# A change to a kernel

A Trainium2 kernel in Tile. Each change is traced through the code before it is run; then its result is given, and at the end why.

## The inputs

From the reference program:

~~~python
D_MODEL = 4096
BATCH = 1
SEQ = 256
DEPTH = 1
MIX_WIDTH = D_MODEL
ML_HEADS = 8
ML_DV = MIX_WIDTH // 2 // ML_HEADS
ML_DQK = ML_DV // 2
ML_WIDTH = ML_HEADS * ML_DV
ML_QK_WIDTH = ML_HEADS * ML_DQK
ML_CHUNK = 64
ML_CONV = 4
NSA_HEADS = 16
NSA_HD = (MIX_WIDTH - ML_WIDTH) // NSA_HEADS
NSA_GROUPS = 4
NSA_HPG = NSA_HEADS // NSA_GROUPS
NSA_WIDTH = NSA_HEADS * NSA_HD
NSA_KV_WIDTH = NSA_GROUPS * NSA_HD
CMP_STRIDE = 16
CMP_LEN = 2 * CMP_STRIDE
CMP_HIDDEN = 2 * NSA_HD
SEL_LEN = 64
SEL_TOPK = 16
SEL_QBLOCK = 64
WIN = 512
WIN_QBLOCK = 128
N_BRANCH = 3
REL_BUCKETS = 32
REL_MAX_DIST = 128
PLE_DIM = 256
EPS = 1e-6
NEG_INF = -1e30
FORCE_SCORE = 1e4
IN_SPLITS = (ML_QK_WIDTH, ML_QK_WIDTH, ML_WIDTH, ML_WIDTH, ML_WIDTH, ML_HEADS, ML_HEADS,
             NSA_WIDTH, NSA_KV_WIDTH, NSA_KV_WIDTH, NSA_KV_WIDTH, NSA_KV_WIDTH,
             NSA_KV_WIDTH, NSA_KV_WIDTH, NSA_HEADS * N_BRANCH, NSA_WIDTH)
IN_WIDTH = sum(IN_SPLITS)
_drawn_inputs = setup_inputs
def setup_inputs(seed: int = 0) -> dict:
    key = jax.random.key(seed)
    ks = jax.random.split(key, 20)
    L = DEPTH
    def nrm(k, shape, s):
        return s * jax.random.normal(k, shape, jnp.float32)
    return {
        'x': nrm(ks[0], (BATCH, SEQ, D_MODEL), 1.0),
        'p': nrm(ks[1], (DEPTH, BATCH, SEQ, PLE_DIM), 1.0),
        'norm_w': 1.0 + nrm(ks[2], (L, D_MODEL), 0.05),
        'w_in': nrm(ks[3], (L, D_MODEL, IN_WIDTH), D_MODEL ** -0.5),
        'ml_conv_w': nrm(ks[4], (L, ML_CONV, 2 * ML_QK_WIDTH), ML_CONV ** -0.5),
        'ml_i_bias': nrm(ks[5], (L, ML_HEADS), 0.1),
        'ml_f_bias': 3.0 + nrm(ks[6], (L, ML_HEADS), 0.5),
        'ml_head_norm_w': 1.0 + nrm(ks[7], (L, ML_HEADS, ML_DV), 0.05),
        'nsa_q_norm_w': 1.0 + nrm(ks[8], (L, NSA_HD), 0.05),
        'nsa_k_norm_w': 1.0 + nrm(ks[9], (L, N_BRANCH, NSA_HD), 0.05),
        'cmp_pe_k': nrm(ks[10], (L, CMP_LEN, NSA_HD), 0.1),
        'cmp_pe_v': nrm(ks[11], (L, CMP_LEN, NSA_HD), 0.1),
        'cmp_k_w1': nrm(ks[12], (L, CMP_LEN * NSA_HD, CMP_HIDDEN), (CMP_LEN * NSA_HD) ** -0.5),
        'cmp_k_w2': nrm(ks[13], (L, CMP_HIDDEN, NSA_HD), CMP_HIDDEN ** -0.5),
        'cmp_v_w1': nrm(ks[14], (L, CMP_LEN * NSA_HD, CMP_HIDDEN), (CMP_LEN * NSA_HD) ** -0.5),
        'cmp_v_w2': nrm(ks[15], (L, CMP_HIDDEN, NSA_HD), CMP_HIDDEN ** -0.5),
        'rel_bias': nrm(ks[16], (REL_BUCKETS, NSA_HEADS), 0.5),
        'w_out': nrm(ks[17], (L, MIX_WIDTH, D_MODEL), MIX_WIDTH ** -0.5),
        'ple_proj': nrm(ks[18], (L, PLE_DIM, D_MODEL), PLE_DIM ** -0.5),
        'ple_gate': nrm(ks[19], (L, D_MODEL, D_MODEL), D_MODEL ** -0.5),
    }
def setup_inputs(seed=0):
    import zlib
    import numpy as np
    out = dict(_drawn_inputs(seed))
    spreads = {}
    factors = {'ml_i_bias': 64.0,
     'ml_head_norm_w': 5.669,
     'nsa_q_norm_w': 8.0,
     'nsa_k_norm_w': 8.0,
     'cmp_pe_k': 8.0,
     'cmp_pe_v': 5.381,
     'rel_bias': 6.063}
    for name, (base, spread) in spreads.items():
        noise = np.random.default_rng([zlib.crc32(name.encode()), seed]).standard_normal(out[name].shape)
        drawn = base * np.exp(spread * noise) if base else spread * noise
        out[name] = __import__('jax').numpy.asarray(drawn.astype(out[name].dtype))
    for name, factor in factors.items():
        out[name] = (out[name] * factor).astype(out[name].dtype)
    return out
~~~

## The kernel

This version passes the check below. Parts that the changes do not touch are left out, as marked.

~~~python
from collections import deque
from contextlib import ExitStack
import numpy as np
import concourse.bass as bass
import concourse.tile as tile
from concourse import mybir
from concourse._compat import with_exitstack
from concourse.masks import make_identity
F32 = mybir.dt.float32
F32R = mybir.dt.float32r
AF = mybir.ActivationFunctionType
OP = mybir.AluOpType
AX = mybir.AxisListType
S = 256
D = 4096
EPS = 1e-6
NEG = -1e30
NCMP = 15
HD = 128
COLS = {"kc": 10256, "vc": 10768, "ks": 11280, "vs": 11792, "kw": 12304, "vw": 12816}
COLS.update({f"nq{i}": 8208 + 512 * i for i in range(4)})
COLS.update({f"mq{i}": 512 * i for i in range(2)})
COLS.update({f"mk{i}": 1024 + 512 * i for i in range(2)})
COLS.update({f"mv{i}": 2048 + 512 * i for i in range(4)})
GATES = [("nz", 0), ("nz", 1), ("mz", 0), ("mo", 0), ("mz", 1), ("mo", 1)]
GATE0 = {"nz": 13376, "mz": 6144, "mo": 4096}
EARLY = {-9: ("vs", "vw"), -8: ("mv0", "mv1"), -7: ("ks", "kw"), -10: ("nq1", "nq0")}
ORDER = ["kc", "vc", "small", -9, -8, -7, -10, "nq2", "nq3", "mq0", "mk0", "mq1", "mk1", "mv2", "mv3"]
WIDE = [n for n in ORDER if n != "small" and n not in EARLY]
LOOK = 3
XN = (16, 19, 22, 25)
RAWB = 6
HALVES = slice(0, 256), slice(256, 512)
def cols(m, j):
    return m[:, :, 256 * j:256 * j + 256]
def stream(m, j, c=slice(0, 512)):
    return m[:, :, 256 * j + c.start // 2:256 * j + c.stop // 2].rearrange("p h b -> p b h")
MIXED = (3, 5, 7, 9, 11, 13)
LATE = (7, 9, 11)
MORE = 1
def _plan(head, mixed, between, tail):
    p = [("C", k) for k in head]
    for m, k in zip(mixed, between):
        ms = m if isinstance(m, tuple) else (m,)
        p += [("a", x) for x in ms] + [("C", k)] + [("c", x) for x in ms]
    return p + [("C", k) for k in tail]
PROJ = [("p", 0), ("p", 1)]
FULL = _plan((0,), (3, 5, 7, (9, 11), 13, 1), (2, 4, 6, 8, 10, 12), (14, 15))
SIX = _plan((0, 1), MIXED, (2, 4, 6, 8, 10, 12), (14, 15))
TWICE = (3, (5, 7), 9, 11, (13, 1))
SHIFT = _plan((0,), TWICE, (2, 4, 6, 8, 10), (12, 14, 15))
PLANS = {g: FULL for g in (-5, -4, -3, -2, 1, 2)}
PLANS[-9] = PLANS[-7] = SIX
PLANS[-8] = _plan((0, 1, 2, 3), (5, 7, 9, 11, 13), (4, 6, 8, 10, 12), (14, 15))
CMP_AT = range(1, 8, 2)
PLANS[-10] = _plan((0, 1, 2, 3, 4, 5), (7, 9, 11, 13), (6, 8, 10, 12), (14, 15))
PLANS[-6] = _plan((0, 1, 2, 3, 4, 5), (7, 9, 11, 13), (6, 8, 10, 12), (14, 15))
PLANS[-1] = PLANS[3] = SHIFT
PLANS[0] = _plan((0, 1, 2, 3, 4, 5, 6), (7, 9, (11, 13)), (8, 10, 12), (14, 15))
PLANS[4] = PLANS[0][:7] + PROJ + PLANS[0][7:]
PLANS.update({g: _plan((0,), (), (), ()) + PROJ + _plan((2,), TWICE, (4, 6, 8, 10, 12), (14, 15)) for g in (5, 6)})
PLANS[7] = _plan((0,), (), (), ()) + PROJ + _plan((1,), MIXED, (2, 4, 6, 8, 10, 12), (14, 15))
class Acc:
    def __init__(self, n):
        self.n, self.i, self.t = n, 0, None
@with_exitstack
def hymba_block(ctx: ExitStack, tc: tile.TileContext, a, out: bass.AP):
    nc = tc.nc
    MM = nc.tensor.matmul
    cp = ctx.enter_context(tc.tile_pool(name="consts", bufs=1))
    sm_ = ctx.enter_context(tc.tile_pool(name="smalls", bufs=1))
    wk = ctx.enter_context(tc.tile_pool(name="work", bufs=1))
    psp = ctx.enter_context(tc.tile_pool(name="psum", bufs=1, space=bass.MemoryType.PSUM))
    drp = ctx.enter_context(tc.tile_pool(name="dram", bufs=1, space=bass.MemoryType.DRAM))
    ctx.enter_context(tc.manual_schedule())
    def bank(bset, i, shape):
        if bset:
            return side(i, shape)
        return psp.tile(shape, F32, tag=f"mm{i // 2}", name=f"mm{i // 2}", bufs=2)
    def main(i, shape):
        return psp.tile(shape, F32, tag=f"mm{i}", name=f"mm{i}", bufs=2)
    def side(i, shape):
        return psp.tile(shape, F32, tag=f"sd{i}", name=f"sd{i}")
    def utile(shape):
        return wk.tile(shape, F32, tag="u", name="u", bufs=3)
    def sqtile(shape):
        return wk.tile(shape, F32, tag="sq", name="sq")
    def stile(shape):
        return wk.tile(shape, F32, tag="s", name="s", bufs=3)
    def pttile(shape):
        return wk.tile(shape, F32, tag="pt", name="pt", bufs=2)
    def small(shape, tag, bufs=2):
        return sm_.tile(shape, F32, tag=tag, name=tag, bufs=bufs)
    tables = deque()
    def const(name, shape):
        t = cp.tile(shape, F32, name=name + "_c")
        tables.append(lambda: nc.sync.dma_start(t, a[name]))
        return t
    pad = sm_.tile([128, 16], F32, name="pad")
    nw = cp.tile([128, 32], F32, name="nw")
# ... lines 101 to 104 left out
    oh = wk.tile([33, 912], F32R, tag="sq", name="oh")
    nc.gpsimd.dma_start(oh[:, 0:864], a["onehot"])
    warm = utile([128, 512])
    nc.vector.memset(warm, 0.0)
    nc.scalar.activation(pad[:, 0:1], warm[:, 1:2], AF.Copy)
    wps = side(3, [128, 512])
    for n in (512, 512, 128):
        MM(wps[:, 0:n], warm[:, 128:256], warm[:, 0:n], start=True, stop=True)
    idn = cp.tile([128, 128], F32, name="idn")
    make_identity(nc, idn)
    epst = cp.tile([128, 1], F32, name="epst")
# ... lines 116 to 125 left out
    w2 = wk.tile([128, 4, 128], F32, tag="w2", name="w2")
    tables.append(lambda: nc.sync.dma_start(w2, a["w2"]))
    rt = cp.tile([128, 2], F32, name="rt")
    cw = cp.tile([128, 3], F32, name="cw")
    biasc = cp.tile([128, 23, 16], F32, name="biasc")
    nc.gpsimd.memset(biasc[:, 15:23], NEG)
    gi = cp.tile([128, 2, 64], F32, name="gi")
    sg = cp.tile([128, 2, 48], F32, name="sg")
    kct = cp.tile([128, 4, 32], F32, name="kct")
    nc.gpsimd.memset(kct, 0.0)
    hmask = cp.tile([128, 4], F32, name="hmask")
# ... lines 137 to 139 left out
    mrow = cp.tile([8, 256], F32, name="mrow")
    gt = cp.tile([128, 3, 8], F32, name="gt")
    em = cp.tile([128, 2, 8], F32, name="em")
    hss = cp.tile([128, 2, 8], F32, name="hss")
    rr = cp.tile([128, 2, 8], F32, name="rr")
    mrow_d = drp.tile([8, 256], F32, name="mrow_d")
    rext_d = drp.tile([16, 384], F32, name="rext_d")
    fifo, urgent, third = deque(), deque(), deque()
    behind = deque()
    done = set()
    def step(queues=None):
        for queue in queues or (urgent, fifo, third):
            if queues is None and queue is fifo and fifo:
                step([third])
            while queue:
                try:
                    next(queue[0])
                    return True
                except StopIteration:
                    queue.popleft()
        return False
    def require(flag):
        n = 0
        while flag not in done:
            n += 1
            assert step() and n < 10000, flag
    def rsqrt(dst, src, n):
        nc.scalar.activation(dst, src, AF.Sqrt, scale=1.0 / n, bias=epst[0:dst.shape[0]])
        nc.vector.reciprocal(dst, dst)
    def scaled(dst, ps, t, eng):
        if eng:
            nc.scalar.activation(dst, ps, AF.Copy, scale=rt[:, t:t + 1])
        else:
            nc.vector.tensor_scalar(dst, ps, rt[:, t:t + 1], None, op0=OP.mult)
# ... lines 174 to 190 left out
    relr = oh[:, 864:896]
    p0 = side(0, [16, 384])
    p1 = side(1, [128, 15, 32])
    def split_rel():
        nc.vector.tensor_copy(relr[:, 0:16], rel33)
        nc.vector.tensor_sub(relr[:, 16:32], rel33, relr[:, 0:16])
    def bias_products():
        for i in range(2):
            MM(p0, relr[:, 16 * i:16 * i + 16], oh[:, 0:384], start=(i == 0), stop=(i == 1))
        for c in range(15):
            i0 = 384 + 128 - 16 * c - 31 + 255
            MM(p1[:, c, :], oh[:, i0:i0 + 128], relr, start=True, stop=True)
    def t_tables():
        rext = stile([16, 384])
        nc.vector.tensor_copy(rext, p0)
        nc.gpsimd.dma_start(rext_d, rext)
        nc.scalar.activation(biasc[:, 0:15], p1[:, :, 0:16], AF.Copy)
        nc.vector.tensor_add(biasc[:, 0:15], p1[:, :, 16:32], biasc[:, 0:15])
        yield
    def evac_u(ps, flag):
        u = utile([128, 2, 512])
        scaled(u[:, 0], ps[0], 0, True)
        scaled(u[:, 1], ps[1], 1, False)
        done.add(flag)
        return u
    def transposed(u, t, of=side):
        p = of(t, [128, 4, 128])
        for i in range(4):
            nc.tensor.transpose(p[:, i, :], u[:, t, i * 128:(i + 1) * 128], idn)
        return p
    held = {}
    def t_c(ps, flag, kv):
        u = evac_u(ps, flag)
        yield
        yield
        ct = wk.tile([128, 4, 256], F32, tag="qt", name="ct", bufs=2)
        held[f"c{kv}"] = ct
        pp = [transposed(u, 0), transposed(u, 1)]
        yield
        nc.scalar.activation(ct[:, :, 0:128], pp[0], AF.Copy)
        nc.vector.tensor_copy(ct[:, :, 128:256], pp[1])
        done.add(f"tc{kv}")
        yield
    xq = [None] * 4
    def t_xp():
        for q in range(4):
            if q % 2 == 0:
                held["xq"] = wk.tile([128, 2, 8, 120], F32, tag=f"nat{q // 2}", name="xq")
# ... lines 239 to 248 left out
    def t_move():
        for kp in (3, 5):
            new = mixed_tiles(kp)
            for to, t in zip(new, cb[kp]):
                nc.scalar.activation(to, t, AF.Copy)
                yield
            cb[kp] = new
        done.add("moved")
    def t_small_evac(ps, flag, st):
        nc.vector.tensor_copy(st, ps[0][:, 0:256])
        done.add(flag)
        yield
    def t_small(st):
        while "own-9" not in done:
            yield
        p = main(0, [128, 2, 64])
        for t in range(2):
            MM(p[:, t, :], st[:, t * 128:(t + 1) * 128], fold, start=True, stop=True)
# ... lines 267 to 271 left out
        yield
        p = main(0, [8, 2, 256])
        for t in range(2):
            for k in range(2):
                nc.tensor.transpose(p[:, k, t * 128:(t + 1) * 128], gi[:, t, 8 * k:8 * k + 8], idn)
        yield
        rows = sqtile([8, 4, 256])
        ones = stile([8, 128])
        nc.gpsimd.memset(ones, 1.0)
# ... lines 281 to 305 left out
        yield
        p = main(0, [128, 5, 8])
        for i, src in enumerate((li[:, 0:128], gx, li[:, 128:256], ft[:, 0:128], ft[:, 128:256])):
            nc.tensor.transpose(p[:, i, :], src, idn[0:8, 0:8])
        yield
        nc.vector.tensor_copy(gt, p[:, 0:3, :])
        nc.scalar.activation(em, p[:, 3:5, :], AF.Exp, scale=-1.0)
        done.add("small")
        yield
    def normed(u, alloc=sqtile):
        sq = alloc([128, 8, 128])
        v = u.rearrange("p t (h d) -> p (t h) d", d=128)
        nc.scalar.activation(sq, v, AF.Square)
        yield
        ss = small([128, 8], "ss8")
        nc.vector.tensor_reduce(ss, sq, axis=AX.X, op=OP.add)
        yield
        nc.scalar.activation(ss, ss, AF.Sqrt, scale=1.0 / HD, bias=epst)
        yield
        nc.vector.reciprocal(ss, ss)
        nc.vector.tensor_tensor(v, v, ss[:, :, None].to_broadcast([128, 8, 128]), op=OP.mult)
        yield
    def t_k(u, br):
        if br == 0:
            for i, n in enumerate(("kh", "kl")):
                held[n] = wk.tile([128, 4, 2, 256], F32R, tag=f"nat{i}", name=n)
        kh, kl = held["kh"], held["kl"]
        yield from normed(u, utile if br else sqtile)
        pp = [transposed(u, 0, main), transposed(u, 1, main)]
        yield
        c = cw[:, br + 1:br + 2]
        for t in range(2):
            r = slice(t * 128, (t + 1) * 128)
            nc.scalar.activation(kh[:, :, br, r], pp[t], AF.Copy, scale=c)
            nc.vector.scalar_tensor_tensor(kl[:, :, br, r], pp[t], c, kh[:, :, br, r], op0=OP.mult, op1=OP.subtract)
        done.add(f"k{br}")
        yield
    def together(*gens):
        under_way = []
        gens = deque(gens)
        while gens or under_way:
            if gens:
                under_way.append(gens.popleft())
            under_way = [x for x in under_way if next(x, x) is not x]
            yield
    def t_cmp1(ps):
        hs = held["hs"] = pttile([128, 256])
        for kv in range(2):
            r = slice(64 * kv, 64 * kv + 60)
            nc.scalar.activation(hs[r], ps[r], AF.Silu)
        done.add("cmp1")
        yield
    def t_cmp2():
        hs = held["hs"]
        hp = wk.tile([128, 2, 4, 128], F32, tag="qt", name="hp", bufs=2)
        nc.gpsimd.memset(hp, 0.0)
        yield
        pp = [main(0, [128, 2, 60]), main(1, [128, 2, 60])]
        for kv in range(2):
            r = slice(64 * kv, 64 * kv + 60)
            for c in range(2):
                nc.tensor.transpose(pp[kv][:, c, :], hs[r, c * 128:(c + 1) * 128], idn[r, r])
        yield
        hk = stile([128, 2, 60])
        nc.vector.tensor_copy(hk, pp[0])
        for h in range(4):
            for c in range(2):
                nc.vector.tensor_copy(hp[:, c, :, 32 * h:32 * h + NCMP],
                                      pp[1][:, c, :].rearrange("p (g b) -> p g b", b=NCMP))
            if h % 2:
                yield
        pk = main(0, [60, 128])
        pv = main(1, [128, 4, 128])
        for c in range(2):
            MM(pk, hk[:, c, :], w2[:, c, :], start=(c == 0), stop=(c == 1))
        for g in range(4):
            for c in range(2):
                MM(pv[:, g, :], hp[:, c, g, :], w2[:, 2 + c, :], start=(c == 0), stop=(c == 1))
        yield
        ss = small([128, 1], "ss1")
        kn = stile([60, 128])
        nc.scalar.activation(kn, pk, AF.Square, accum_out=ss[0:60])
        vh, vl = held["vcmp"] = [wk.tile([128, 4, 128], F32R, tag=tag, name=n)
                                 for n, tag in (("vh", "vcmp"), ("vl", "w2"))]
        nc.scalar.activation(vh, pv, AF.Copy)
        nc.vector.tensor_sub(vl, pv, vh)
        yield
        rsqrt(ss[0:60], ss[0:60], HD)
        kn = stile([60, 128])
        nc.scalar.activation(kn, pk, AF.Copy, scale=ss[0:60, 0:1])
        yield
        p = main(1, [128, 60])
        nc.tensor.transpose(p, kn, idn[0:60, 0:60])
        yield
        nc.vector.tensor_scalar(kct[:, :, 0:NCMP], p.rearrange("p (g b) -> p g b", b=NCMP), cw[:, 0:1], None, op0=OP.mult)
        done.add("cmp")
        yield
    unread = deque()
    def t_evac(ps, flag):
        held[flag] = evac_u(ps, flag)
        unread.append(flag)
        yield
    def t_norm(flag, g):
        while g and f"bd{g - 1}" not in done:
            yield
        yield from normed(held[flag])
        done.add(f"n{flag}")
    def t_nq(flag, g):
        while f"n{flag}" not in done:
            yield
        u = held.pop(flag)
        pp = [transposed(u, 0), transposed(u, 1)]
        unread.remove(flag)
        yield
        qh, ql = (wk.tile([128, 4, 256], F32R, tag="qt", name=n, bufs=2) for n in ("qh", "ql"))
        qt = sqtile([128, 4, 256])
        for t in range(2):
            r = slice(t * 128, (t + 1) * 128)
            nc.scalar.activation(qh[:, :, r], pp[t], AF.Copy)
            nc.vector.tensor_sub(ql[:, :, r], pp[t], qh[:, :, r])
        yield
        nc.scalar.activation(qt[:, :, 0:128], pp[0], AF.Copy)
        nc.vector.tensor_copy(qt[:, :, 128:256], pp[1])
        tb = {}
        def load_tb(h):
            tb[h] = wk.tile([128, 256], F32, tag="tb", name="tb", bufs=4)
            nc.gpsimd.dma_start(tb[h], bass.AP(tensor=rext_d.tensor,
                                               offset=rext_d.offset + (4 * g + h) * 384 + 1,
                                               ap=[[1, 128], [1, 256]]))
# ... lines 435 to 437 left out
        while "cmp" not in done:
            yield
        pt_ = side(1, [128, 256])
        for h in range(4):
            MM(pt_[32 * h:32 * h + 32], kct[:, g, :], qt[:, h, :], start=True, stop=True)
# ... lines 443 to 445 left out
        bd = wk.tile([128, 2, 4, 128], F32R, tag="sq", name="bd")
# ... lines 447 to 451 left out
        yield
        pc = side(2, [128, 2, 4, 32])
        for t in range(2):
            nc.tensor.transpose(pc[:, t].rearrange("p h c -> p (h c)"), ct[:, t * 128:(t + 1) * 128], idn)
# ... lines 456 to 466 left out
        def cmp_exp():
            nc.scalar.activation(scv, scv, AF.Exp)
        def cmp_scale():
            sm = small([128, 8], "sm8")
            nc.vector.tensor_reduce(sm, scv, axis=AX.X, op=OP.add)
            nc.vector.reciprocal(sm, sm)
            nc.vector.tensor_tensor(sm.rearrange("p (t h) -> p t h", t=2), sm.rearrange("p (t h) -> p t h", t=2),
                                    sg4[:, :, 4 * g:4 * g + 4, 0], op=OP.mult)
            nc.vector.tensor_tensor(scv, scv, sm[:, :, None].to_broadcast([128, 8, NCMP]), op=OP.mult)
            for t in range(2):
                nc.vector.tensor_tensor(scv[:, 4 * t:4 * t + 4], scv[:, 4 * t:4 * t + 4],
                                        mask01[:, t, None, :].to_broadcast([128, 4, NCMP]), op=OP.mult)
        def cmp_trans():
            pp = psd["c"] = side(3, [128, 2, 128])
            for t in range(2):
                nc.tensor.transpose(pp[:, t, :], sc[:, 4 * t:4 * t + 4, :].rearrange("p h c -> p (h c)"), idn)
        def cmp_values(pct):
            for t in range(2):
                for i, j in ((0, 0), (1, 0), (0, 1)):
                    MM(o[t].rearrange("p h d -> p (h d)"), pct[i][:, t, :], bd[:, j].rearrange("p h d -> p (h d)"),
                       start=(i, j) == (0, 0), stop=False)
        o = [side(2, [128, 4, 128]), side(3, [128, 4, 128])]
        kh, kl, v = held["kh"], held["kl"], held["v"]
        units = [(h, t) for h in range(4) for t in range(2)]
        sb, mx, sums, ptb, psd = {}, {}, {}, {}, {}
        def scores(i):
            h, t = units[i]
            n = 128 * (t + 1)
            psd[i] = side(0, [128, n, 2])
            r = slice(t * 128, (t + 1) * 128)
            k2, kl2 = (m[:, g, :, 0:n].rearrange("p b s -> p s b") for m in (kh, kl))
            MM(psd[i], qh[:, h, r], k2, start=True, stop=False)
            MM(psd[i], ql[:, h, r], k2, start=False, stop=False)
            MM(psd[i], qh[:, h, r], kl2, start=False, stop=True)
            if t == 0 and h + 2 < 4:
                load_tb(h + 2)
        def bias_max(i):
            h, t = units[i]
            n = 128 * (t + 1)
            sb[i] = stile([128, 2, n])
            bias = tb[h][:, n - 1::-1] if n == 256 else tb[h][:, 127::-1]
            nc.vector.tensor_tensor(sb[i], psd[i].rearrange("p s b -> p b s"), bias[:, None, :].to_broadcast([128, 2, n]), op=OP.add)
            mx[i] = small([128, 2], "mx2", 3)
            nc.vector.tensor_reduce(mx[i], sb[i], axis=AX.X, op=OP.max, negate=True)
        def expo(i):
            sums[i] = small([128, 2], "sm2", 3)
            for b in range(2):
                nc.scalar.activation(sb[i][:, b], sb[i][:, b], AF.Exp, bias=mx[i][:, b:b + 1],
                                     accum_out=sums[i][:, b:b + 1])
        def coef(i):
            h, t = units[i]
            nc.vector.reciprocal(sums[i], sums[i])
            nc.vector.tensor_mul(sums[i], sums[i], sg4[:, t, 4 * g + h, 1:3])
        def scale(i):
            for b in range(2):
                nc.scalar.activation(sb[i][:, b], sb[i][:, b], AF.Copy, scale=sums[i][:, b:b + 1])
        def trans(i):
            h, t = units[i]
            psd[i] = side(1, [128, 2, t + 1, 128])
            for b in range(2):
                for s in range(t + 1):
                    nc.tensor.transpose(psd[i][:, b, s, :], sb[i][:, b, s * 128:(s + 1) * 128], idn)
        def copy_pt(i):
            h, t = units[i]
            ptb[i] = pttile([128, 2, t + 1, 128])
            nc.vector.tensor_copy(ptb[i], psd[i])
        def pv(i):
            h, t = units[i]
            for b in range(2):
                for s in range(t + 1):
                    MM(o[t][:, h, :], ptb[i][:, b, s, :], v[:, s, b, g * 128:(g + 1) * 128],
                       start=False, stop=(i == 6 + t and b == 1 and s == t))
        def at(f, i):
            if 0 <= i < 8:
                f(i)
        for i in range(12):
# ... lines 543 to 554 left out
            elif i == 2:
                pct = [sm_.tile([128, 2, 128], F32R, tag="pct", name="pct", bufs=1),
                       wk.tile([128, 2, 128], F32R, tag="tb", name="pcl", bufs=4)]
# ... lines 558 to 566 left out
        if g % 2 == 0:
            nat[2 + g // 2] = wk.tile([128, 2, 1024], F32, tag=f"nat{2 + g // 2}", name=f"y{2 + g // 2}")
# ... lines 569 to 573 left out
    def t_mqk(flag, k, j):
        u = held.pop(flag)
        pp = [transposed(u, 0), transposed(u, 1)]
# ... lines 577 to 591 left out
        r = wk.tile([128, 4, 256], F32, tag="qt", name="mqk", bufs=2)
# ... lines 593 to 595 left out
    def new_mv(i):
        mv = wk.tile([128, 2080], F32, tag="ab"[i], name="mv")
        held[f"mv{i}"] = mv[:, 0:2056].rearrange("p (t h d) -> p t h d", t=2, h=4)
        nc.gpsimd.memset(held[f"mv{i}"][:, :, :, 256:257], 1.0)
    def t_mv(ps, flag, j):
        if j == 2:
            new_mv(1)
        for t in range(2):
            scaled(held["mv1"][:, t, 2 * (j % 2):2 * (j % 2) + 2, 0:256],
                   ps[t].rearrange("p (h d) -> p h d", d=256), t, t == 0)
        done.add(flag)
        yield
    def t_mlstm(j):
# ... lines 609 to 612 left out
        def load_m(hl):
            mbs[hl] = wk.tile([128, 2, 128], F32, tag="tb", name="mb", bufs=4)
            nc.gpsimd.dma_start(mbs[hl], bass.AP(tensor=mrow_d.tensor, offset=mrow_d.offset + (4 * j + hl) * 256,
                                                 ap=[[0, 128], [1, 256]]))
        for hl in range(2):
            load_m(hl)
        y = nat[j] = wk.tile([128, 2, 1024], F32, tag=f"nat{j}", name=f"y{j}")
        yield
        st = [{} for _ in range(4)]
        def scores(hl):
            ps = st[hl]["ps"] = side(hl % 2, [128, 3, 128])
            MM(ps[:, 0:2, :].rearrange("p a b -> p (a b)"), k[:, hl, 0:128], q[:, hl, :], start=True, stop=True)
            MM(ps[:, 2, :], k[:, hl, 128:256], q[:, hl, 128:256], start=True, stop=True)
        def decay(hl):
            h, mb = 4 * j + hl, mbs.pop(hl)
            if hl + 2 < 4:
                load_m(hl + 2)
            w = st[hl]["w"] = stile([128, 3, 128])
            tm = st[hl]["tm"] = stile([128, 2, 128])
            nc.vector.tensor_tensor(tm, mb, future[:, None, :].to_broadcast([128, 2, 128]), op=OP.add)
            nc.scalar.activation(w[:, 1], mb[:, 1], AF.Exp, bias=gt[:, 1, h:h + 1], scale=-1.0)
        def decay2(hl):
            h, w, tm = 4 * j + hl, st[hl]["w"], st[hl]["tm"]
            nc.scalar.activation(w[:, 0], tm[:, 0], AF.Exp, bias=gt[:, 0, h:h + 1], scale=-1.0)
            nc.scalar.activation(w[:, 2], tm[:, 1], AF.Exp, bias=gt[:, 2, h:h + 1], scale=-1.0)
        def weigh(hl):
            sc = st[hl]["sc"] = pttile([128, 3, 128])
            nc.vector.scalar_tensor_tensor(sc, st[hl]["ps"], 128 ** -0.5, st[hl]["w"], op0=OP.mult, op1=OP.mult)
        def values(hl):
            sc = st[hl]["sc"]
            n = st[hl]["n"] = [side(2, [128, 257]), side(3, [128, 257])]
            MM(n[0], sc[:, 0], v[:, 0, hl, :], start=True, stop=True)
            MM(n[1], sc[:, 1], v[:, 0, hl, :], start=True, stop=False)
            MM(n[1], sc[:, 2], v[:, 1, hl, :], start=False, stop=True)
# ... lines 647 to 673 left out
    def new_stat(c):
        sh[c] = wk.tile([128, 4, 256], F32R, tag=f"sh{c}", name=f"sh{c}")
        sl[c] = wk.tile([128, 4, 256], F32R, tag=f"sl{c}", name=f"sl{c}")
    cb = {}
    def mixed_tiles(kp, tag="b"):
        if tag == "e":
            if kp in (3, 7, 11):
                held["cb"] = wk.tile([128, 2, 2, 4, 128], F32R, tag={3: "a", 7: "nat2", 11: "nat3"}[kp], name="cb")
            t = held["cb"][:, int(kp in (5, 9, 13))]
            return t[:, 0], t[:, 1]
        if tag == "t":
            return [[wk.tile([128, 2, 128], F32R, tag="tb", name="cb", bufs=4) for _ in range(2)] for _ in range(2)]
        if kp == MORE:
            t = wk.tile([128, 2, 4, 128], F32R, tag="a" if tag == "b" else "b", name="cb")
        elif kp in (3, 5):
            t = wk.tile([128, 2, 4, 128], F32R, tag="qt", name="cb", bufs=2)
        elif kp == 7:
            t = wk.tile([128, 2, 4, 128], F32R, tag="sq", name="cb")
        elif kp == 13:
            return [wk.tile([128, 4, 128], F32R, tag="pt", name="cb", bufs=2) for _ in range(2)]
        else:
            if kp == 9:
                held["cb"] = wk.tile([128, 2, 2, 4, 128], F32R, tag=tag, name="cb")
            t = held["cb"][:, int(kp == 11)]
        return t[:, 0], t[:, 1]
    def runs(t, v):
        return [(t[i], v[:, 2 * i:2 * i + 2]) for i in range(2)] if isinstance(t, list) else [(t, v)]
# ... lines 701 to 721 left out
    def t_late():
        while "ml0" not in done:
            yield
        yield from t_mix(LATE[1:], "x", "a")
    def t_stat(chunks, weighted, bset=1, pace=2, pause=0):
        def chunk(c, col0, gate, flag):
            src, o = nat[col0 // 1024], col0 % 1024
# ... lines 729 to 788 left out
            done.add(flag + "m")
        under_way, waiting = deque(), deque(chunks)
        while under_way or waiting:
            for _ in range(len(under_way)):
                g = under_way.popleft()
                if next(g, g) is not g:
                    under_way.append(g)
            if waiting and pause <= 0 and waiting[0][2] in done:
                g = chunk(*waiting.popleft())
                next(g)
                under_way.append(g)
                pause = pace - (pace > 1 and len(waiting) % 2)
            pause -= 1
            yield
    units = []
    def gemm_unit(src, mm, pre=None, post=None, kind="wide"):
        units.append(dict(src=src, mm=mm, pre=pre, post=post, kind=kind))
    ngroup = [0]
    evq = []
    def wide_group(name, w, stat_flag, post, marks=None):
# ... lines 809 to 813 left out
        def start():
            if prev:
                require(prev)
            box["ps"] = [psp.tile([128, 512], F32, tag=tag or f"mm{t}", name=tag or f"mm{t}", bufs=2) for t in range(2)]
        for u in range(16):
            def mm(hi, lo, u=u):
                for j in range(2):
                    c, k = divmod(2 * u + j, 4)
                    first, last = (u == 0 and j == 0), (u == 15 and j == 1)
                    for s, m, st in ((sh, hi, first), (sl, hi, False)):
                        for t in range(2):
                            MM(box["ps"][t], s[c][:, k, t * 128:(t + 1) * 128], stream(m, j), start=st, stop=False)
                    for t in range(2):
                        MM(box["ps"][t], sh[c][:, k, t * 128:(t + 1) * 128], stream(lo, j), start=False, stop=last)
            def pre(u=u):
                if u == 0:
                    start()
                if stat_flag and u % 2 == 0:
                    require(f"{stat_flag}{u // 2}")
            def fin(u=u):
                if marks and u % 2:
                    done.add(f"{marks}{u // 2}")
                if u == 15:
                    post(box["ps"], flag)
            gemm_unit(w[u], mm, pre, fin)
    def add(*gens):
        fifo.extend(gens)
    xraw = {}
    def split_x(k):
        c, kk = divmod(k, 4)
        if kk == 0:
            new_stat(c)
        x = xraw[c][:, kk]
        nc.scalar.activation(sh[c][:, kk], x, AF.Copy, scale=nw[:, k:k + 1])
        nc.vector.scalar_tensor_tensor(sl[c][:, kk], x, nw[:, k:k + 1], sh[c][:, kk],
                                       op0=OP.mult, op1=OP.subtract)
    def evac(ps, flag):
        while len(unread) > 1:
            assert step()
        urgent.append(t_evac(ps, flag))
# ... lines 854 to 881 left out
    def small_group():
        flag = "ev_small"
        box = {}
        def post():
            st = pttile([128, 256])
            urgent.append(t_small_evac(box["ps"], flag, st))
            add(t_small(st), t_move())
        prev = evq[-2]
        evq.append(flag)
        def pre():
            require(prev)
            box["ps"] = [psp.tile([128, 512], F32, tag=f"mm{t}", name=f"mm{t}", bufs=2) for t in range(2)]
        for u in range(4):
            def mm(hi, lo, u=u):
                for j in range(8):
                    c, k = divmod(8 * u + j, 4)
                    MM(box["ps"][0][:, 0:256], hi[:, j], sh[c][:, k], start=(u == 0 and j == 0), stop=False)
                    MM(box["ps"][0][:, 0:256], hi[:, j], sl[c][:, k], start=False, stop=(u == 3 and j == 7))
# ... lines 900 to 903 left out
        def pre():
            if u == 0:
                require("own-9")
                cbox["ps"] = main(1, [128, 256])
            if u % 4 == 0:
                require(f"xq{u // 4}")
        def mm(raw, _):
            o = cbox["ps"]
            for j in range(2):
                l = 2 * u + j
                for kv in range(2):
                    MM(o[64 * kv:64 * kv + 60], xq[l // 8][:, l % 8, 60 * kv:60 * kv + 60],
                       raw[:, j, 256 * kv:256 * kv + 256], start=(l == 0), stop=(l == 31))
        gemm_unit(a["w1"][u], mm, pre, (lambda: urgent.append(t_cmp1(cbox["ps"]))) if u == 15 else None, kind="raw")
    def t_p():
        pr = utile([128, 2, 256])
        nc.sync.dma_start(pr, a["p"])
        yield
        ph, pl = (wk.tile([128, 2, 256], F32R, tag=tag, name=n) for n, tag in (("ph", "w2"), ("pl", "vcmp")))
        nc.scalar.activation(ph, pr, AF.Copy)
        nc.vector.tensor_sub(pl, pr, ph)
        held["ph"], held["pl"] = ph, pl
        done.add("p")
        yield
    def load_x(g, t):
        if t == 0:
            nat[g] = wk.tile([128, 2, 1024], F32, tag=f"nat{g}", name=f"x1_{g}")
        nc.sync.dma_start(nat[g][:, t], a["x"][t * 128:(t + 1) * 128, g * 1024:(g + 1) * 1024])
    def t_x1_oth(g, oth):
        p1, q5, q6, p7 = (o.t for o in oth)
        nd = nat[g]
# ... lines 935 to 949 left out
    def t_x1_own(g, own):
        while f"mix{g}" not in done:
            yield
        for j in range(2):
            for t in range(2):
                c = nat[g][:, t, 512 - 512 * j:1024 - 512 * j]
                nc.vector.tensor_add(c, own[t][j].t, c)
        done.add(f"own{g}")
        yield
    def t_out_oth(g, oth, us):
        p1, q5, q6, p7 = (o.t for o in oth)
        us[:] = [utile([128, 2, 512]), utile([128, 2, 512])]
        tmp = utile([128, 2, 512])
        x, v = us[0][:, 0], tmp[:, 1]
        nc.scalar.activation(tmp[:, 0], q6, AF.Copy)
        nc.scalar.activation(us[1][:, 0], p1, AF.Copy)
        nc.vector.tensor_sub(v, p1, tmp[:, 0])
        yield
        nc.vector.tensor_sub(x, q5, v)
        nc.vector.tensor_add(us[1][:, 1], p7, v)
        yield
        nc.vector.scalar_tensor_tensor(us[0][:, 1], p7, -1.0, x, op0=OP.mult, op1=OP.add)
        done.add(f"oth{g}")
        done.add(f"mix{g}")
        yield
    def t_out_own(g, own, us, pj):
        while f"mix{g}" not in done:
            yield
        x1 = nat[g - 4]
        if g == 7:
            parts = [(j, t, c) for j in range(2) for t in range(2) for c in (HALVES if t and j else (slice(0, 512),))]
            for i, second in ((0, 0), (1, 0), (0, 1), (1, 1), (2, 0), (3, 0), (2, 1), (4, 0), (3, 1), (4, 1)):
                j, t, c = parts[i]
                if not second:
                    nc.vector.tensor_add(us[j][:, t, c], own[t][j].t[:, c], us[j][:, t, c])
                    nc.scalar.activation(us[j][:, t, c], us[j][:, t, c], AF.Sigmoid)
                else:
                    w, c0 = us[j][:, t, c], 512 - 512 * j + c.start
                    n = c.stop - c.start
                    nc.vector.tensor_tensor(w, w, pj[:, j, t, c], op=OP.mult)
# ... lines 990 to 993 left out
        for j in range(2):
            for t in range(2):
                nc.vector.tensor_add(us[j][:, t], own[t][j].t, us[j][:, t])
        done.add(f"own{g}")
        yield
        for j in range(2):
            u = us[j]
            nc.scalar.activation(u, u, AF.Sigmoid)
            nc.vector.tensor_tensor(u, u, pj[:, j], op=OP.mult)
# ... lines 1003 to 1006 left out
            yield
    def t_gate_own(g, own, us):
        while f"mix{g}" not in done:
            yield
        for j in range(2):
            for t in range(2):
                nc.vector.tensor_add(us[j][:, t], own[t][j].t, us[j][:, t])
        done.add(f"own{g}")
        yield
        kind, i = GATES[g + 6]
        y = nat[2 + i] if kind == "nz" else nat[i]
        for j in range(2):
            u, c0 = us[j], 512 - 512 * j
            for t in range(2):
                nc.scalar.activation(u[:, t], u[:, t], AF.Sigmoid if kind == "mo" else AF.Silu, scale=rt[:, t:t + 1])
# ... lines 1022 to 1031 left out
    def t_early_own(g, own, us):
        while f"mix{g}" not in done:
            yield
        for j in range(2):
            for t in range(2):
                nc.vector.tensor_add(us[j][:, t], own[t][j].t, us[j][:, t])
        done.add(f"own{g}")
        yield
        if g == -9:
            held["v"] = wk.tile([128, 2, 2, 512], F32, tag="b", name="vsw")
        elif g == -8:
            new_mv(0)
        for j in range(2):
            for t in range(2):
                if g == -9:
                    scaled(held["v"][:, t, 1 - j], us[j][:, t], t, t == 0)
                elif g == -8:
                    scaled(held["mv0"][:, t, 2 - 2 * j:4 - 2 * j, 0:256],
                           us[j][:, t].rearrange("p (h d) -> p h d", d=256), t, t == 0)
                else:
                    scaled(us[j][:, t], us[j][:, t], t, t == 0)
            yield
        if g == -7:
            add(together(t_k(us[1], 0), t_k(us[0], 1)))
            third.append(t_cmp2())
        elif g == -10:
            for i in range(2):
                flag = f"ev_nq{i}"
                held[flag] = us[i]
                unread.append(flag)
                third.append(t_norm(flag, i))
                add(t_nq(flag, i))
    def emit(seq):
        for acc, s, m in seq:
            MM(acc.t, s, m, start=acc.i == 0, stop=acc.i == acc.n - 1)
            acc.i += 1
    def pair_group(g, w, stat):
        plan = PLANS[g]
        bset = (g + (g < -6)) % 2
        nC, nM = (sum(1 for kind, _ in plan if kind == x) for x in "Ca")
        own = [[Acc(6 * nC + (0 if (t, j) == (1, 0) else 3 * nM)) for j in range(2)] for t in range(2)]
        oth = [Acc(3 * nM) for _ in range(4)]
        us, pj, raw, left, tail = [], {}, {}, {c: 2 for c in range(8)}, []
        def start():
            if g == -9:
                for flag in ("ev_kc", "ev_vc", "ev_small"):
                    require(flag)
            elif g == -10:
                require("oth-7")
            elif g == -6:
                require("ev_mv2")
                require("ev_mv3")
            else:
                require(f"oth{g - 1}")
            if g in (0, 4):
                require(f"{stat}1")
            for i, (t, j) in enumerate(((0, 0), (1, 0), (0, 1), (1, 1))):
                own[t][j].t = bank(bset, (0, 2, 2, 0)[i] if g == -9 else i, [128, 512])
        def start_oth():
            for flag in {-9: ("tc1",), -8: ("own-9", "small", "cmp1"), -7: ("own-8", "moved"), -10: ("own-7", "k1", "cmp"),
                         -6: ("ml1",)}.get(g, (f"own{g - 1}",)):
                require(flag)
            require(f"{stat}7")
            if g >= 4:
                require(f"pj{g}")
            for i in range(4):
                oth[i].t = bank(1 - bset, i, [128, 512])
        def blocks(kp):
            c, b = kp // 2, 2 * (kp % 2)
            return lambda k, t: (sh[c][:, b + k, t * 128:(t + 1) * 128], sl[c][:, b + k, t * 128:(t + 1) * 128])
        def product(acc, st, hi, lo):
            return [(acc, st[0], hi), (acc, st[1], hi), (acc, st[0], lo)]
        def both(*products):
            emit([p for ps in zip(*products) for p in ps])
        def mixed(kp, i):
            return [t[i // 2][:, i % 2] if isinstance(t, list) else t[:, i] for t in cb[kp]]
        def new_activations(g, chunks, b):
            if g < 0:
                add(t_stat([(c, (c * 512 + 2048) % 4096, f"p1_{c}", f"y{c}") for c in chunks], range(16), b, 1 + b, 2 - 2 * b))
            else:
                add(t_stat([(c, c * 512, f"p2_{c}", f"r{c}") for c in chunks], (), b, 1 + b, 2 - 2 * b))
        def finish(kp):
            if g in (-1, 3):
                left[kp // 2] -= 1
                if not left[kp // 2]:
                    done.add(f"p{1 + (g == 3)}_{kp // 2}")
        first, first_a = [True], [True]
        def unit(src, split, mm, kp=None, opens=False, post=None):
            def pre():
                if first[0]:
                    start()
                    first[0] = False
                if kp is not None:
                    require(f"{stat}{kp // 2}" + ("m" if opens else ""))
                if opens and first_a[0]:
                    start_oth()
                    first_a[0] = False
            units.append(dict(src=src, mm=mm, pre=pre, post=post, kind="pair", split=split))
        def sums(kp, k):
            r0, r = raw[kp]
            if k == 0:
                nc.vector.tensor_add(cols(r0, 1), cols(r0, 1), cols(r0, 0))
            elif k == 1:
                nc.vector.tensor_add(cols(r0, 0), cols(r0, 0), cols(r, 0))
            else:
                nc.vector.tensor_add(cols(r, 0), cols(r, 0), cols(r0, 1))
                nc.vector.tensor_add(cols(r, 1), cols(r, 1), cols(r, 0))
        opened = deque()
        def split_and_sum(r, kp=None):
            low = split_all(r)
            def rest():
                hl = low()
                if opened and opened[0][0] != kp:
                    sums(*opened.popleft())
                return hl
            return rest
        def c_unit(kp, k, last):
            split = split_and_sum
            def mm(hi, lo):
                bl = blocks(kp)
                if last:
# ... lines 1153 to 1161 left out
                    for c in HALVES:
                        for i in range(4):
                            bl, k_, hi, lo = tail[i]
                            for s, m in ((0, hi), (1, hi), (0, lo)):
                                MM(own[t][j].t[:, c], bl(k_, t)[s], stream(m, j, c), start=False, stop=i == 3 and m is lo and c is HALVES[1])
                    return
                for j in range(2):
                    both(*(product(own[t][j], bl(k, t), stream(hi, j), stream(lo, j)) for t in range(2)))
            def post():
                if k:
                    finish(kp)
            unit(w[kp, k], split, mm, kp, post=post)
        def a_units(kp):
            def split1(r):
                raw[kp] = [r]
                return split_one(r)
            def split2(r):
                raw[kp].append(r)
                low = split_all(r, keep=True)
                def rest():
                    hl = low()
                    sums(kp, 0)
                    opened.extend(((kp, 1), (kp, 2)))
                    return hl
                return rest
            def mm1(hi, lo):
                emit(product(oth[0], blocks(kp)(0, 0), stream(hi, 0), stream(lo, 0)))
            def mm2(hi, lo):
                both(product(own[0][0], mixed(kp, 2), stream(hi, 0), stream(lo, 0)),
                     product(own[0][1], blocks(kp)(1, 0), stream(hi, 1), stream(lo, 1)))
# ... lines 1192 to 1194 left out
            def mm1(hi, lo):
                both(product(oth[3], mixed(kp, 1), stream(hi, 0), stream(lo, 0)),
                     product(oth[1], mixed(kp, 3), stream(hi, 1), stream(lo, 1)))
            def mm2(hi, lo):
                both(product(oth[2], mixed(kp, 0), stream(hi, 0), stream(lo, 0)),
                     product(own[1][1], blocks(kp)(1, 1), stream(hi, 1), stream(lo, 1)))
            def post():
                finish(kp)
                if last:
                    urgent.append(t_x1_oth(g, oth) if 0 <= g < 4 else t_out_oth(g, oth, us))
                    if g in (-1, 3):
                        new_activations(g, range(2), 0)
            unit(None, lambda _: split_and_sum(raw[kp][0], kp), mm1)
            unit(None, lambda _: split_and_sum(raw[kp][1], kp), mm2, post=post)
        def p_unit(j):
            box = {}
            def pre():
                require("p")
                require(f"own{g - 1}")
                if g == 4:
                    require("r7")
                box["ps"] = [bank(1 - bset, 2 * j + t, [128, 512]) for t in range(2)]
            def mm(hi, lo):
                ps, ph, pl = box["ps"], held["ph"], held["pl"]
                for t in range(2):
                    tk = slice(t * 128, (t + 1) * 128)
                    for k in range(2):
                        MM(ps[t], ph[:, k, tk], stream(hi, k), start=(k == 0), stop=False)
                        MM(ps[t], pl[:, k, tk], stream(hi, k), start=False, stop=False)
                        MM(ps[t], ph[:, k, tk], stream(lo, k), start=False, stop=(k == 1))
            def t_pj():
                if j == 0:
                    pj[0] = wk.tile([128, 2, 2, 512], F32, tag="a", name="pj")
                for t in range(2):
                    nc.scalar.activation(pj[0][:, j, t], box["ps"][t], AF.Copy)
                if j == 1:
                    done.add(f"pj{g}")
                yield
# ... lines 1233 to 1251 left out
                def late(t=t, after=after):
                    if after:
                        after()
                    require("y5" if g == 0 else "y7")
                    load_x(g, t)
# ... lines 1257 to 1293 left out
    def load(n):
# ... lines 1295 to 1299 left out
        raws[n] = wk.tile([128, 8, 64] if units[n]["kind"] == "narrow" else [128, 2, 512], F32, tag="raw", name="raw", bufs=RAWB)
# ... lines 1301 to 1305 left out
        if n in XN:
            j = XN.index(n)
            nat[j] = wk.tile([128, 2, 1024], F32, tag=f"nat{j}", name=f"xn{j}")
# ... lines 1309 to 1312 left out
    def split_tiles():
        return (wk.tile([128, 2, 512], F32R, tag="whi", name="whi", bufs=LOOK + 1),
                wk.tile([128, 2, 512], F32R, tag="wlo", name="wlo", bufs=LOOK + 1))
    def split_all(r, keep=False):
        hi, lo = split_tiles()
        nc.scalar.activation(hi, r, AF.Copy)
        def low():
            nc.vector.tensor_sub(lo, r, hi)
            held_raw[0] -= not keep
            return hi, lo
        return low
    def split_one(r):
        hi, lo = split_tiles()
        nc.scalar.activation(cols(hi, 0), cols(r, 1), AF.Copy)
        def low():
            nc.vector.tensor_sub(cols(lo, 0), cols(r, 1), cols(hi, 0))
            return hi, lo
        return low
    lows = {}
    def split_high(n):
# ... lines 1333 to 1338 left out
        elif kind == "narrow":
            hl = wk.tile([128, 8, 128], F32R, tag="whi", name="whl", bufs=LOOK + 1)
            nc.scalar.activation(hl[:, :, 0:64], r, AF.Copy)
            def low():
                nc.vector.tensor_sub(hl[:, :, 64:128], r, hl[:, :, 0:64])
                held_raw[0] -= 1
                return hl, None
# ... lines 1346 to 1369 left out
    N = len(units)
    loads = deque(n for n in range(N) if units[n]["src"] is not None)
    def load_some():
        while loads and held_raw[0] < RAWB:
            held_raw[0] += 1
            load(loads.popleft())
# ... lines 1376 to 1407 left out
def _bucket(dist):
    n = np.maximum(dist, 0)
    nf = np.maximum(n, 1).astype(np.float32)
    large = 16 + (np.log(nf / np.float32(16)) / np.float32(np.log(8.0)) * np.float32(16)).astype(np.int32)
    return np.where(n < 16, n, np.minimum(large, 31))
def _onehot():
    d = np.concatenate([np.arange(384) - 128, np.arange(480) - 255])
    o = np.zeros((33, d.size), np.float32)
    o[np.where(d < 0, 32, _bucket(d)), np.arange(d.size)] = 1.0
    return o
def _blocks(w, cols):
    k = w.shape[0]
    o = np.empty((len(cols), k // 256, 128, 2, 512), w.dtype)
    for g, c in enumerate(cols):
        b = w[:, c:c + 512]
        o[g] = b.reshape(k // 256, 2, 128, 256, 2).transpose(0, 2, 4, 1, 3).reshape(k // 256, 128, 2, 512)
    return o
def _pairs(w):
    v = w.reshape(16, 2, 128, -1, 2, 256, 2)[:, :, :, :, ::-1].transpose(3, 0, 1, 2, 6, 4, 5)
    return np.ascontiguousarray(v).reshape(-1, 16, 2, 128, 2, 512)
# ... lines 1428 to 1465 left out
def kernel(**inputs):
    import concourse.bacc as _bacc
    from concourse.bass_utils import run_bass_kernel_spmd as _run
    arrays = _layout({n: np.asarray(v) for n, v in inputs.items()})
    nc = _bacc.Bacc("TRN2", target_bir_lowering=False, num_devices=1, dynamic_dma_scratch_size=4096)
    args = {n: nc.dram_tensor(f"in_{n}", v.shape, mybir.dt.from_np(v.dtype), kind="ExternalInput").ap()
            for n, v in arrays.items()}
    out = nc.dram_tensor("out_x", (S, D), F32, kind="ExternalOutput").ap()
    with tile.TileContext(nc) as tc:
        hymba_block(tc, args, out)
    r = _run(nc, [{f"in_{n}": v for n, v in arrays.items()}], core_ids=[0])
    return r.results[0]["out_x"].reshape(1, S, D)
~~~

## The check

Each version is built for the chip and then run in the instruction-level simulator with its race detector on. The run must end, and the outputs must be finite and agree with the reference within bounds. A version can fail by a data race, a semaphore race, a deadlock, NaN or inf, wrong values, a read of memory that it has not written, or a refusal by the build. The simulator fills memory that was never written with NaN and refuses most reads of bytes that still belong to an earlier tile. Tile gives a tile its slot at its first write; tiles of one tag take their slots in the order in which the code first writes them, while other ready work may be reordered; a deadlock over slots is found when the kernel is built. The race detector takes semaphore waits and drains, with what follows from them, as order. Queue order serves between TensorE's matmuls and transposes, except in the row-tile case below; on another engine it does not order a compute instruction's write after an earlier compute instruction's read, whatever the distance. It also counts as data races, when nothing orders them, two engines on one PSUM bank and 32-partition quadrant, reads included; two matmuls from different row tiles of one tiling mode into one bank and quadrant; and two Pool instructions in which different Q7 cores both read or both write the same 16 partitions, the cores being counted from each operand's start partition. A wait on an engine's compute instruction covers its earlier compute instructions. Most reads of SBUF or PSUM bytes last written under another tensor's name are refused, padding included.

## Change 1, to the kernel above

~~~diff
--- before.py
+++ after.py
@@ -52,7 +52,7 @@
 PLANS = {g: FULL for g in (-5, -4, -3, -2, 1, 2)}
 PLANS[-9] = PLANS[-7] = SIX
 PLANS[-8] = _plan((0, 1, 2, 3), (5, 7, 9, 11, 13), (4, 6, 8, 10, 12), (14, 15))
-CMP_AT = range(1, 8, 2)
+CMP_AT = range(0, 8, 2)
 PLANS[-10] = _plan((0, 1, 2, 3, 4, 5), (7, 9, 11, 13), (6, 8, 10, 12), (14, 15))
 PLANS[-6] = _plan((0, 1, 2, 3, 4, 5), (7, 9, 11, 13), (6, 8, 10, 12), (14, 15))
 PLANS[-1] = PLANS[3] = SHIFT
@@ -214,7 +214,7 @@
         done.add(flag)
         return u
     def transposed(u, t, of=side):
-        p = of(t, [128, 4, 128])
+        p = of(t if of is side else 0, [128, 4, 128])
         for i in range(4):
             nc.tensor.transpose(p[:, i, :], u[:, t, i * 128:(i + 1) * 128], idn)
         return p
@@ -312,8 +312,8 @@
         nc.scalar.activation(em, p[:, 3:5, :], AF.Exp, scale=-1.0)
         done.add("small")
         yield
-    def normed(u, alloc=sqtile):
-        sq = alloc([128, 8, 128])
+    def normed(u):
+        sq = sqtile([128, 8, 128])
         v = u.rearrange("p t (h d) -> p (t h) d", d=128)
         nc.scalar.activation(sq, v, AF.Square)
         yield
@@ -330,7 +330,7 @@
             for i, n in enumerate(("kh", "kl")):
                 held[n] = wk.tile([128, 4, 2, 256], F32R, tag=f"nat{i}", name=n)
         kh, kl = held["kh"], held["kl"]
-        yield from normed(u, utile if br else sqtile)
+        yield from normed(u)
         pp = [transposed(u, 0, main), transposed(u, 1, main)]
         yield
         c = cw[:, br + 1:br + 2]
@@ -340,13 +340,13 @@
             nc.vector.scalar_tensor_tensor(kl[:, :, br, r], pp[t], c, kh[:, :, br, r], op0=OP.mult, op1=OP.subtract)
         done.add(f"k{br}")
         yield
-    def together(*gens):
-        under_way = []
-        gens = deque(gens)
+    def together(apart, *gens):
+        under_way, gens, n = [], deque(gens), 0
         while gens or under_way:
-            if gens:
+            if gens and n % apart == 0:
                 under_way.append(gens.popleft())
             under_way = [x for x in under_way if next(x, x) is not x]
+            n += 1
             yield
     def t_cmp1(ps):
         hs = held["hs"] = pttile([128, 256])
@@ -360,7 +360,8 @@
         hp = wk.tile([128, 2, 4, 128], F32, tag="qt", name="hp", bufs=2)
         nc.gpsimd.memset(hp, 0.0)
         yield
-        pp = [main(0, [128, 2, 60]), main(1, [128, 2, 60])]
+        p = main(1, [128, 2, 2, 60])
+        pp = [p[:, 0], p[:, 1]]
         for kv in range(2):
             r = slice(64 * kv, 64 * kv + 60)
             for c in range(2):
@@ -374,8 +375,8 @@
                                       pp[1][:, c, :].rearrange("p (g b) -> p g b", b=NCMP))
             if h % 2:
                 yield
-        pk = main(0, [60, 128])
         pv = main(1, [128, 4, 128])
+        pk, p = (lambda m: (m[0:60, 0:128], m[:, 128:188]))(main(1, [128, 188]))
         for c in range(2):
             MM(pk, hk[:, c, :], w2[:, c, :], start=(c == 0), stop=(c == 1))
         for g in range(4):
@@ -394,7 +395,6 @@
         kn = stile([60, 128])
         nc.scalar.activation(kn, pk, AF.Copy, scale=ss[0:60, 0:1])
         yield
-        p = main(1, [128, 60])
         nc.tensor.transpose(p, kn, idn[0:60, 0:60])
         yield
         nc.vector.tensor_scalar(kct[:, :, 0:NCMP], p.rearrange("p (g b) -> p g b", b=NCMP), cw[:, 0:1], None, op0=OP.mult)
@@ -1052,7 +1052,7 @@
                     scaled(us[j][:, t], us[j][:, t], t, t == 0)
             yield
         if g == -7:
-            add(together(t_k(us[1], 0), t_k(us[0], 1)))
+            add(together(3, t_k(us[1], 0), t_k(us[0], 1)))
             third.append(t_cmp2())
         elif g == -10:
             for i in range(2):
@@ -1095,7 +1095,7 @@
             if g >= 4:
                 require(f"pj{g}")
             for i in range(4):
-                oth[i].t = bank(1 - bset, i, [128, 512])
+                oth[i].t = bank(1 - bset, (2, 0, 0, 2)[i] if g == -10 else i, [128, 512])
         def blocks(kp):
             c, b = kp // 2, 2 * (kp % 2)
             return lambda k, t: (sh[c][:, b + k, t * 128:(t + 1) * 128], sl[c][:, b + k, t * 128:(t + 1) * 128])
~~~

### Trace

1. The hunks, in order.
- `CMP_AT` goes from 1,3,5,7 to 0,2,4,6: placement of the compression units.
- `transposed`: with `of=main` both tiles take tag `mm0`; side calls unchanged.
- `normed`: always `sqtile` (tag `sq`, one slot).
- `t_k`: branch 1 no longer takes a `u` tile for `sq`.
- `together(apart, ...)`: a new generator starts every `apart` steps.
- `t_cmp2`: the two transpose outputs share one `mm1` tile [128,2,2,60].
- `t_cmp2`: `pk` = `m[0:60, 0:128]` and `p` = `m[:, 128:188]` share one `mm1` tile; `pv` also `mm1`.
- The later `p = main(1, [128, 60])` is removed.
- `together(3, ...)`.
- Group -10: `oth` banks use indices (2,0,0,2).

2. `CMP_AT`. Its use is among the left-out lines, as are most of `t_xp`, `t_mix` and the unit loop. The printed `pre` keeps `require("own-9")` at `u == 0` and `require(f"xq{u // 4}")`, so the guards travel with the units. Nothing printed shows a fault from the shift.

3. `together(3, A, B)`, A = `t_k(us[1], 0)`, B = `t_k(us[0], 1)`.
- n=0: A Square into sq. n=1: A `tensor_reduce` reads sq. n=2: A Sqrt.
- n=3: B appended; A reciprocal and multiply; B Square into a new sq tile.
- n=4: A transposes; B reduce. n=5: A copies to `kh`/`kl`; B Sqrt. n=6: A ends; B multiply.
- n=7: B transposes. n=8: B copies, `k1` set.
Does B's sq wait on a later reader? A's last sq read is issued at n=1, B's first write at n=3. The single slot is free in issue order. `held["kh"]` is set at n=0, before B reads it at n=3.

4. `mm0` slots (`bufs=2`). A takes both at n=4 and its readers are issued at n=5; B writes at n=7. `t_cmp2` no longer uses `mm0`. Group -7 has bset = (-7+1)%2 = 0, so its `own` sits in `mm0`,`mm0`,`mm1`,`mm1`, read by the adds of `t_early_own` before `t_k` is added. Group -10 has bset = (-10+1)%2 = 1: `own` on side banks, `oth` on main, opened after `require` of "own-7", "k1", "cmp". No cycle appears among printed lines.

5. `oth` of group -10. `bank(0, i)` uses tag `mm{i // 2}`: (2,0,0,2) gives `mm1`,`mm0`,`mm0`,`mm1`. Two tiles per tag, two slots each, four distinct banks. That fits.

6. `mm1` slots in `t_cmp2`. Tile 1: 2·2·60·4 = 960 B. Its readers, the copies into `hk` and `hp`, are issued before `pk` is written. First writes follow the order `m` (through `pk`), then `pv`. `m` takes the second slot, `pv` takes tile 1's slot after its release. `m`: 188·4 = 752 B, `pv`: 2048 B, each within one bank. Slots close.

7. Tile `m`. `pk` accumulates c=0 (start), c=1 (stop) with nothing between in that bank. It is read by two ScalarE activations (Square, then Copy into `kn`). The transpose into `m[:, 128:188]` reads the second `kn`, so it waits for the Copy, which is the last read of `pk`; a wait on that ScalarE instruction covers the Square. The Trainium skill, "PSUM — Partial Sum Buffer", says a first matmul clears written-bits and not data; `pk` is finished by then in any case. The VectorE read of `p` covers 128 partitions × 60 columns, all written by the transpose. Partitions 60..127 of columns 0:128 are never read. This tile is sound.

8. Tile 1, the merged transposes. The loop:
`nc.tensor.transpose(pp[kv][:, c, :], hs[r, c * 128:(c + 1) * 128], idn[r, r])` with `r = slice(64 * kv, 64 * kv + 60)`.
- kv=0, c=0: inputs on partitions 0..59, output columns 0:60, all 128 partitions.
- kv=0, c=1: inputs 0..59, columns 60:120.
- kv=1, c=0: inputs on partitions 64..123, columns 120:180.
- kv=1, c=1: inputs 64..123, columns 180:240.
The Trainium skill, "TensorE: Matmul & The Clock Gate", says the row position of a tile follows the SBUF start partition of the operands, and that a transpose is a matmul. So kv=0 runs in the row tile at 0 and kv=1 in the row tile at 64. Both have 60 contraction rows and 128 output partitions, hence the same tiling mode. Before the change the two went to `mm0` and `mm1`, different banks. Now both write one bank, in all four quadrants.

9. Is anything ordering (kv=0, c=1) before (kv=1, c=0)? The four transposes are issued back to back, with the `yield` only after both loops. The column ranges are disjoint, so no data dependency joins them. Tile gives these transposes, which write one bank of one tile, queue order only, and queue order does not serve across row tiles of one tiling mode in one bank and quadrant. Could a wait of the kv=1 transpose cover it indirectly? Its inputs are `hs[64:124]`, written by the Silu of `t_cmp1`, and `idn`. That Silu depends on the compression matmuls into `cbox["ps"]`, earlier than these transposes, and `hs` is written before any of them. No wait on the kv=1 transposes follows from completion of the kv=0 ones. The Trainium skill, "PSUM — Partial Sum Buffer", states that different row tiles cannot access the same bank at once and that software must synchronise them. The check counts two matmuls from different row tiles of one tiling mode into one bank and quadrant as a data race. That is this pair.

10. Other places. The readers of tile 1 are all VectorE copies, traced after all four transposes, so Tile makes them wait for the transposes and they add no second conflict. The compression matmuls into `o[64 * kv:64 * kv + 60]` use column tiles on different quadrants and are untouched. SBUF use does not grow; one `u` allocation is dropped, which only eases the three `u` slots. All new operands are fp32 in PSUM at element-aligned offsets (240, 480, 720 B; 512 B for `p`), legal for TensorE, ScalarE and VectorE.

11. Weighing. The row-tile conflict in tile 1 of `t_cmp2` follows from printed lines and holds on every schedule, since no semaphore separates the kv=0 and kv=1 transposes. A slot deadlock from the earlier `CMP_AT` would be met first, at build, but no printed line shows one. The forecast is a data race on the `mm1` bank between the transposes from partitions 0..59 and those from 64..123.

Verdict before the run: it fails with a data race (chance of passing: 10 in 100).

### Result

The version failed with a data race.

~~~text
PsumBankConflict: PSUM bank conflict (core 0): PE WRITE(mm1_3265) and the earlier PE WRITE(mm1_3265) both use PSUM bank 5, partitions 0-31, and nothing orders them: the earlier instruction is PE instruction #1710 and engine PE is only synchronized with PE instructions through #1660. PSUM collision: two Tensor Engine matmuls from different row tiles (stationary operands at SBUF partitions 0 and 64, tiling mode 64x128) write the same PSUM bank quadrant (partitions 0-127 and 0-127) without ordering. The PE array runs different row tiles of one tiling mode concurrently; on trn2 this is NRT error 1004 (PSUM_COLLISION) at 4 or more fp32 columns per matmul and silently wrong sums at 1-2 columns.
Prior Instruction I-3267 :  PE Matmult out=[dt.float32@mm1_3265_set+60:[[240, 128], [1, 60]]] in=[dt.float32@idn_86_set:[[128, 60], [1, 60]], dt.float32@pt_1997_set+128:[[256, 60], [1, 128]]] start_tensor_calc=True stop_tensor_calc=True is_transpose=True tile_size=(64, 128) tile_position=(0, 0) 
Current Instruction I-3268 :  PE Matmult out=[dt.float32@mm1_3265_set+120:[[240, 128], [1, 60]]] in=[dt.float32@idn_86_set+8256:[[128, 60], [1, 60]], dt.float32@pt_1997_set+16384:[[256, 60], [1, 128]]] start_tensor_calc=True stop_tensor_calc=True is_transpose=True tile_size=(64, 128) tile_position=(64, 0) 
~~~

## Trying a fix

Steps 8 and 9 found it: I-3267 and I-3268 are the transposes kv=0, c=1 and kv=1, c=0, at rows 0 and 64, both in mm1_3265. The repair needs separate banks; two `mm1` tiles supply them and leave `mm0` free.

~~~diff
--- before.py
+++ after.py
@@ -361,6 +361,5 @@
         nc.gpsimd.memset(hp, 0.0)
         yield
-        p = main(1, [128, 2, 2, 60])
-        pp = [p[:, 0], p[:, 1]]
+        pp = [main(1, [128, 2, 60]), main(1, [128, 2, 60])]
         for kv in range(2):
             r = slice(64 * kv, 64 * kv + 60)
~~~

Each row tile now writes its own bank. The two tiles fill both `mm1` slots; `m` and `pv` take them after the copies into `hk` and `hp`, issued earlier in the same generator, so no slot waits on later work. The `oth` tiles of group -10 wait for "cmp". In `m`, `kn` orders the last transpose after the reads of `pk`. The remaining risk is a hidden fault in left-out lines around `CMP_AT` or the `sq` tag. Chance of passing: 85 in 100.

The patched version passed the check.

The run confirms the separate banks: the patched version passes the check, and was not run on a chip. The patch cures the fault and adds no wait between the two pairs of transposes. It gives up only the merged tile, so both `mm1` slots are held at that point; `mm0` stays free of `t_cmp2`. The try said that the repair needs separate banks; that was too strict, since a wait that orders the kv=1 transposes after the kv=0 ones would also remove the conflict. The other hunks passed together and were not tested singly.

## Why change 1 failed

The deciding rule is in the message and in the check: two matmuls from different row tiles of one tiling mode must not write one bank and quadrant without an order between them. Before the change, `main(0, ...)` and `main(1, ...)` gave the transposes two banks. A chip would be harmed too: the message gives error 1004 at 4 or more fp32 columns per matmul, and each transpose writes 60 (not run on a chip).

The trace in hindsight. Steps 8 and 9 decided it and hold. Step 2 rested on left-out lines for `CMP_AT`, and step 4 argued slots from printed lines alone. The failing version got past the build, so the shifted `CMP_AT`, the shared `sq` slot, the `mm0` tiles and the `oth` indices brought no slot deadlock; the patched version keeps all of these and passes. The trace named no second fault, and the runs showed none.

To carry over. When a change merges matmul or transpose outputs into one PSUM tile, check the SBUF start partitions of each writer's operands: writers from different row tiles of one tiling mode, here 0 and 64, need separate banks, separate quadrants of the bank, or a wait or an explicit drain, even with disjoint columns.
